# A change to a kernel

A Trainium2 kernel in raw Bass. Each change is traced through the code before it is run; then its result is given, and at the end why.

## The inputs

From the reference program:

~~~python
D_MODEL = 1024
BATCH = 1
SEQ = 256
DEPTH = 2
CHUNK = 128
N_SGU_GROUPS = 8
SGU_WIDTH = D_MODEL
SGU_GROUP = SGU_WIDTH // N_SGU_GROUPS
DIFF_HEAD_DIM = 64
N_DIFF_HEADS = D_MODEL // (2 * DIFF_HEAD_DIM)
DIFF_QK_WIDTH = N_DIFF_HEADS * 2 * DIFF_HEAD_DIM
DIFF_V_WIDTH = N_DIFF_HEADS * 2 * DIFF_HEAD_DIM
Q_BLOCK = 128
ROPE_THETA = 10000.0
N_BRANCH = 2
IN_WIDTH = 2 * SGU_WIDTH + 2 * DIFF_QK_WIDTH + DIFF_V_WIDTH + N_BRANCH * D_MODEL
SPLITS = [SGU_WIDTH, 2 * SGU_WIDTH, 2 * SGU_WIDTH + DIFF_QK_WIDTH,
          2 * SGU_WIDTH + 2 * DIFF_QK_WIDTH,
          2 * SGU_WIDTH + 2 * DIFF_QK_WIDTH + DIFF_V_WIDTH]
D_FF = 2816
ALPHA = (2.0 * DEPTH) ** 0.25
BETA = (8.0 * DEPTH) ** -0.25
LN_EPS = 1e-5
CHUNK_2 = 64
HEAD_DIM = 64
NORM_EPS = 1e-6
D_RWKV = D_MODEL // 2
N_RWKV_HEADS = D_RWKV // HEAD_DIM
D_CONV = D_MODEL // 2
CONV_WIDTH = 31
LORA_DECAY = 64
LORA_ICLR = 64
LORA_GATE = 128
GN_EPS = 1e-5 * HEAD_DIM
CONV_LN_EPS = 1e-5
N_C_LAYERS = DEPTH // 2
def setup_inputs(seed=0):
    out = dict(first_inputs(seed))
    for name, value in second_inputs(seed + 1).items():
        if name != "x":
            out[name + "_2"] = value
    return out
def setup_inputs(seed=0):
    import zlib
    import numpy as np
    out = dict(_drawn_inputs(seed))
    spreads = {}
    factors = {'gate_b': 8.0,
     'sgu_ln_g': 8.0,
     'sgu_ln_b': 8.0,
     'sgu_b': 8.0,
     'diff_ln_g': 8.0,
     'a_lnx_g_2': 4.812,
     'a_lnx_b_2': 3.525,
     'b_ln_g_2': 3.396,
     'b_ln_b_2': 3.613,
     'c_q_norm_g_2': 7.673,
     'c_k_norm_g_2': 8.0}
    for name, (base, spread) in spreads.items():
        noise = np.random.default_rng([zlib.crc32(name.encode()), seed]).standard_normal(out[name].shape)
        drawn = base * np.exp(spread * noise) if base else spread * noise
        out[name] = __import__('jax').numpy.asarray(drawn.astype(out[name].dtype))
    for name, factor in factors.items():
        out[name] = (out[name] * factor).astype(out[name].dtype)
    return out
~~~

## The kernel

This version passes the check below. Parts that the changes do not touch are left out, as marked.

~~~python
import math
from contextlib import ExitStack, contextmanager
import numpy as np
import concourse.bass as bass
import concourse.mybir as mybir
P = 128
T = 256
TB = T // P
D = 1024
KT = D // P
FF = 2816
STEP = 256
STEPS = FF // STEP
DEPTH = 2
HALF = 512
# ... lines 16 to 37 left out
class Counts:
# ... lines 39 to 41 left out
    def so_far(self, name):
        v = self.seen.get(name, 0)
        for i, per_pass in self.loops:
            if per_pass.get(name, 0):
                v = i * per_pass[name] + v
        return v
    def count(self, name, k=1):
        self.seen[name] = self.seen.get(name, 0) + k
    def next(self, name, k=1):
        self.count(name, k)
        return self.so_far(name)
# ... lines 53 to 55 left out
    def loop(self, n, which):
        per_pass = PER_PASS.get(which, {})
        before = dict(self.seen)
        self.hold()
        with self.engine.Fori(0, n) as i:
            self.loops.append((i, per_pass))
            yield i
            self.loops.pop()
        grew = {k: v - before.get(k, 0) for k, v in self.seen.items() if v != before.get(k, 0)}
        assert grew == per_pass, (which, grew)
        for k, v in grew.items():
# ... lines 67 to 76 stand in the diff
        "norm_gains_2", "ffn_w_gate_2", "ffn_w_up_2", "ffn_w_down_2", "a_w_in_2", "a_shift_mu_2",
        "a_decay_up_2", "a_decay_base_2", "a_iclr_up_2", "a_iclr_base_2", "a_gate_up_2", "a_k_k_2", "a_k_a_2",
        "a_r_k_2", "a_lnx_g_2", "a_lnx_b_2", "b_conv_w_2", "b_conv_b_2", "b_ln_g_2", "b_ln_b_2", "ab_w_out_2",
        "c_w_in_2", "c_forget_bias_2", "c_q_norm_g_2", "c_k_norm_g_2", "c_w_out_2")
def program(nc, a, out):
    f32, f32r, bf16 = mybir.dt.float32, mybir.dt.float32r, mybir.dt.bfloat16
    ACT = mybir.ActivationFunctionType
    ALU = mybir.AluOpType
    X = mybir.AxisListType.X
    ds = bass.ds
    ctx = ExitStack()
    ctx.enter_context(nc.allow_non_contiguous_dma("small parameters"))
    def sb(name, shape, dt=f32):
        return ctx.enter_context(nc.sbuf_tensor(name, shape, dt))
    arena_at = -(-nc.sbuf_base // 32) * 32
    arena = sb("arena", [P, 15360])
    assert nc.sbuf_base == arena_at + 4 * 15360
    wf = [sb(f"wf{s}", [P, UNIT])[:, :] for s in range(4)]
# ... lines 95 to 102 stand in the diff
    hT_at = -(-nc.sbuf_base // 32) * 32
    hTh = [sb("hTh", [P, 2, T], f32r)]
    hTl = [sb("hTl", [P, 2, T], f32r)]
    assert nc.sbuf_base == hT_at + 2 * 4 * 2 * T
    hid = sb("hid", [P, TB, STEP])
    sil = sb("sil", [P, TB, STEP])
    gains = sb("gains", [P, 2, D])
    ident = sb("ident", [P, P])
    mhalf = sb("mhalf", [P, P + 1])
    scale = mhalf[:, P:P + 1]
    stats = sb("stats", [P, 2, 6])
    mv = sb("mv", [P, TB, 2])
    ve = sb("ve", [P, TB])
    rstd = sb("rstd", [P, TB])
    ssq = sb("ssq", [P, 4])
    bank = [ctx.enter_context(nc.psum_tensor(f"bank{i}", [P, HALF], f32)) for i in range(8)]
# ... lines 119 to 131 left out
    for s, (f_at, h_at, l_at) in enumerate(((4096, 6144, 8192), (0, 10240, 12288)), 4):
        wf.append(part(f_at, UNIT))
        wh.append(over(f"wh{s}", h_at, UNIT)[:, :])
        wl.append(over(f"wl{s}", l_at, UNIT)[:, :])
    hTh.append(over("hTh1", 2048, 2, T))
    hTl.append(over("hTl1", 2560, 2, T))
# ... lines 138 to 146 left out
    rope1 = hid[:, :, :].rearrange("p b n -> p (b n)")
    rope2 = sil[:, :, :].rearrange("p b n -> p (b n)")
    qh, kh = ([t[:, w, :] for t in (hid, sil)] for w in range(2))
# ... lines 150 to 162 left out
    lam_c = part(14984, 4)
    laminit = part(14988, DEPTH, 2)
    dgain = part(14992, P)
    negm_f, identb_f = part(15120, P), part(15248, 64)
    negm_wide, identb = negm_f.bitcast(bf16), identb_f.bitcast(bf16)
    negm = negm_wide[:, P:T]
    names = []
    def new(*ns):
        names.extend(ns)
# ... lines 172 to 178 stand in the diff
    new("rope", "rope_tr", "qk_ready")
    new("s_ready0", "s_ready1", "smax", "e_ready", "a_ready", "a_tr", "aT_ready", "o_ready", "o_out")
    new("o_sq", "hb_ready", "gate_on", "m_ready", "lam_e", "lam_s", "qh_ready", "out_st")
    new("sq", "x_new", "done", "head_var", "head_rstd", "c_ld", "sel_ready", "fsq", "fabs", "fln", "cumT_ready", "eT1_tr", "eT1_ready")
    new("mu_ld", "ab_ld", "late_ld", "q_ready", "prev0_ld", "prev1_ld", "lmix", "lora_ready", "lora_tr", "loraT_ready", "ups_mm", "za_ready")
    new("sag_ready", "g_ready", "cum_mm", "exp_ready", "tot_mm", "tot_ready", "kk_ready", "kk_sq", "k_new", "ab_ready", "rk_ready")
    new("cw_tr", "cw_ready", "glu_ready", "glu_tr", "gluT_ready", "conv_done", "convT", "conv_n", "yb_ready", "v_in")
    new("rows_tr", "rows_ready", "gram_mm", "gram_ready", "n_ready", "turned", "z_mm", "zp_ready", "d_mm", "d_ready", "dt_mm", "dt_ready")
    new("w_mm", "w_ready", "u_mm", "u_ready", "s_mm", "state_in", "y_mm", "yc_ready", "yc_sq", "ya_ready")
    new("made", "rk_made", "bonus_done", "post_made")
    SEM = {n: ctx.enter_context(nc.semaphore(n)) for n in names}
# ... lines 190 to 226 left out
    lora_up = hid[:, :, :].rearrange("p b n -> p (b n)")
    gate_up = sil[:, :, :].rearrange("p b n -> p (b n)")
# ... lines 229 to 240 left out
    N_t, D_t, DT_t, Z_t = ([wf[s][:, g * HALF:(g + 1) * HALF].rearrange("p (a t) -> p a t", a=4) for g in range(4)]
                           for s in range(4))
    rows_T = [nc.alloc_sbuf_tensor_at(f"rows_T{b}", [P, 4, 4, P], f32, offset=xT_at + 4 * KT * T * b) for b in range(TB)]
# ... lines 244 to 256 left out
    fsq_k = [fgate[:, b, HALF:D] for b in range(TB)]
# ... lines 258 to 261 left out
    cumh, cuml = hTh[0][0:FOX, 0, :], hTl[0][0:FOX, 0, :]
# ... lines 263 to 265 left out
    fabs = hid.rearrange("p b n -> p (b n)")[0:FOX, 0:T]
# ... lines 267 to 269 left out
    selr = wh[5][0:FOX, :].rearrange("p (a t) -> p a t", a=FOX)
    fsq = (rope1, rope2)
    @block.sync
    def _(sp):
        c = Counts(sp, SEM["held"])
        def load(s, *pieces):
            sp.wait_ge(SEM[f"lo{s}"], c.so_far(f"lo{s}"))
            c.count(f"lo{s}")
            for dst, src in pieces:
                sp.dma_start(dst, src).then_inc(SEM[f"ld{s}"], 16)
        def rows(w):
            return w.rearrange("(k p) n -> p k n", p=P)
        def up_unit(w1, w3, j, s, h):
            dst = wf[s].rearrange("p (k n) -> p k n", k=4)
            load(s, *((dst[:, :, m * STEP:(m + 1) * STEP],
                       rows(w)[:, 4 * h:4 * h + 4, ds(j * STEP, STEP)]) for m, w in enumerate((w1, w3))))
        def up(w1, w3, j, s):
            for h in range(2):
                up_unit(w1, w3, j, s + h, h)
        def down(w2, j, s=2):
            load(s, (wf[s].rearrange("p (k n) -> p k n", k=2), rows(w2[ds(j * STEP, STEP), :])))
        def half_panel(w, col, s, h):
            load(s, (wf[s].rearrange("p (k n) -> p k n", k=4), rows(w)[:, 4 * h:4 * h + 4, ds(col, HALF)]))
# ... lines 293 to 295 left out
        def ffn(w1, w3, w2, led=False):
# ... lines 297 to 306 left out
        sp.dma_start(ident[:, :], a["c_ident"]).then_inc(SEM["const_ld"], 16)
# ... lines 308 to 360 left out
    def _(pool):
# ... lines 362 to 365 left out
        def power(dst, src, n, got, to):
            pool.wait_ge(SEM[got], c.next(got))
            pool.tensor_tensor(dst, src, mhalf[:, 0:n], ALU.pow).then_inc(SEM[to], 1)
# ... lines 369 to 379 left out
        for l in range(DEPTH):
# ... lines 381 to 385 left out
            for dst, src in ((sgu_gb[:, 0, :], bcast_row(a["sgu_ln_g"][l:l + 1, :], D)),
# ... lines 387 to 391 left out
                pool.dma_start(dst, src).then_inc(SEM["sgu_ld"], 16)
# ... lines 393 to 420 left out
        for dst, src in ((mu_lora, bcast_row(mu[0:1, 1536:1792], LORA)), (mu_k, bcast_row(mu[0:1, RW:2 * RW], RW)),
                         (decay_base, bcast_row(a["a_decay_base_2"], RW))):
            pool.dma_start(dst, src).then_inc(SEM["mu_ld"], 16)
# ... lines 424 to 429 left out
        for dst, src in ((lora_up[0:64, :], a["a_decay_up_2"][0]),
                         (lora_up[64:128, :], a["a_iclr_up_2"][0])):
            pool.dma_start(dst, src).then_inc(SEM["ab_ld"], 16)
        pool.wait_ge(SEM["pool"], c.next("pool"))
        def shift(dst, src, got):
            pool.wait_ge(SEM["q_ready"], c.next("q_ready"))
            pool.dma_start(dst[1:P, :, :], src[0:P - 1, :, :]).then_inc(SEM[got], 16)
            pool.dma_start(dst[0:1, 1, :], src[P - 1:P, 0, :]).then_inc(SEM[got], 16)
        shift(lora_p, lora_q, "prev0_ld")
        for dst, src in ((gate_up, a["a_gate_up_2"][0]), (k_a, bcast_row(a["a_k_a_2"], RW)),
                         (iclr_base, bcast_row(a["a_iclr_base_2"], RW))):
            pool.dma_start(dst, src).then_inc(SEM["ab_ld"], 16)
        shift(kp, kq, "prev1_ld")
        for dst, src in ((convw_rows[0:31, :], a["b_conv_w_2"][0]), (convw_rows[31:32, :], a["b_conv_b_2"]),
                         (mu_r, bcast_row(mu[0:1, 0:RW], RW))):
            pool.dma_start(dst, src).then_inc(SEM["ab_ld"], 16)
# ... lines 446 to 450 left out
        for dst, src in ((r_k, bcast_row(a["a_r_k_2"].rearrange("o h n -> o (h n)"), RW)),
                         (conv_g, bcast_row(a["b_ln_g_2"], RW)), (conv_b, bcast_row(a["b_ln_b_2"], RW)),
                         (lnx_g, bcast_row(a["a_lnx_g_2"], RW)), (lnx_b, bcast_row(a["a_lnx_b_2"], RW))):
            pool.dma_start(dst, src).then_inc(SEM["late_ld"], 16)
        shift(kp, kq, "prev0_ld")
        shift(kp, kq, "prev1_ld")
        def product(dst, s0, s1, op=ALU.mult):
            pool.tensor_tensor(dst, s0, s1, op).then_inc(SEM["made"], 1)
            pool.wait_ge(SEM["made"], c.next("made"))
        pool.wait_ge(SEM["ab_ld"], c.next("ab_ld", 16 * 9))
        for g in range(4):
            pool.wait_ge(SEM["gram_ready"], c.next("gram_ready"))
            pool.tensor_tensor(N_t[g], N_t[g], four(ident[:, :]), ALU.add).then_inc(SEM["n_ready"], 1)
# ... lines 464 to 472 left out
        product(r_t, r_t, both(lnx_b), ALU.add)
# ... lines 474 to 486 left out
        for dst, src in loads:
            pool.dma_start(dst, src).then_inc(SEM["c_ld"], 16)
# ... lines 489 to 505 left out
    def _(act):
        c = Counts(act, SEM["held"])
        def prep(s, dmas=1):
            act.wait_ge(SEM[f"ld{s}"], c.next(f"ld{s}", 16 * dmas))
            act.wait_ge(SEM[f"used{s}"], c.so_far(f"used{s}"))
            c.count(f"used{s}")
            act.activation(wh[s], wf[s], ACT.Copy).then_inc(SEM[f"hi{s}"], 1)
        def take_x(b, banks=(6, 7)):
            for r in range(2):
                act.wait_ge(SEM["tr"], c.next("tr"))
                act.activation(xTh[:, 4 * r:4 * r + 4, b * P:(b + 1) * P],
                               bank[banks[r]][:, :].rearrange("p (k t) -> p k t", k=4), ACT.Copy).then_inc(SEM["xt_hi"], 1)
        def silu(b, bk):
            act.activation(sil[:, b, :], bank[bk][:, 0:STEP], ACT.Silu).then_inc(SEM["h_silu"], 1)
        def first_up(b, bk):
            act.wait_ge(SEM["up"], c.next("up"))
            silu(b, bk)
        def take_hidden(b, i):
            act.wait_ge(SEM["ht_tr"], c.next("ht_tr"))
            act.activation(hTh[i][:, :, b * P:(b + 1) * P],
                           bank[6][:, :].rearrange("p (k t) -> p k t", k=2)[:, :, b * P:(b + 1) * P], ACT.Copy)\
               .then_inc(SEM["ht_hi"], 1)
        def square_sum(b):
            if b == 0:
                act.wait_ge(SEM["half"], c.next("half"))
            else:
                act.wait_ge(SEM["used3"], c.so_far("used3"))
            for h in range(2):
                act.activation(y[:, b, h * HALF:(h + 1) * HALF], bank[2 * b + h][:, :], ACT.Square,
# ... lines 535 to 539 left out
        def ffn(before, after):
# ... lines 541 to 548 left out
            first_up(0, 5)
            take_x(1)
            take_hidden(0, 0)
            act.wait_ge(SEM["used5"], c.so_far("used5"))
            silu(1, 4)
            take_hidden(1, 1)
            prep(0, 2)
            act.wait_ge(SEM["used1"], c.so_far("used1"))
            silu(1, 5)
            take_hidden(1, 0)
# ... lines 559 to 574 stand in the diff
            first_up(0, 4)
            take_hidden(0, 1)
            if after:
                prep(5, lead)
            if not after or norm[0]:
                square_sum(0)
            else:
                c.count("half")
            if after:
                prep(0, lead)
                if norm[1]:
                    new_square_sum(0)
            act.wait_ge(SEM["used1"], c.so_far("used1"))
            silu(1, 5)
# ... lines 589 to 600 left out
        def out_of_mixer(norm):
            if norm[0]:
                square_sum(0)
            else:
                c.count("half")
# ... lines 606 to 618 left out
        for dst, src in ((mhalf[:, :], a["c_mhalf"]), (cs, a["c_rope"]), (tri, a["c_tri"]), (laminit, a["c_laminit"]),
                         (negm_f, a["c_negm"]), (identb_f, a["c_identb"])):
            act.dma_start(dst, src).then_inc(SEM["const_ld"], 16)
# ... lines 622 to 626 left out
        for l in range(DEPTH):
            ffn(LN, (1, LN))
            into_mixer(LN)
            def to_uv(i, p):
                return lambda b, t: act.activation(uv[:, i, b, p * HALF:(p + 1) * HALF], t, ACT.Gelu)
# ... lines 632 to 640 left out
            def take_panel(n):
                for b in range(TB):
                    act.wait_ge(SEM["rope_tr"], c.next("rope_tr"))
                    act.activation(qkT[:, n // 2, 4 * (n % 2):4 * (n % 2) + 4, b * P:(b + 1) * P],
                                   bank[6 + b][:, :].rearrange("p (h t) -> p h t", h=4), ACT.Copy,
# ... lines 646 to 651 left out
            evac(3, 1, lambda b, t: act.activation(val[:, b, 0:HALF], t, ACT.Copy))
            take_panel(3)
            preps(1)
            evac(1, 0, lambda b, t: act.activation(val[:, b, HALF:D], t, ACT.Copy))
            preps(0)
            def exps(h):
# ... lines 658 to 660 left out
                for j in range(4):
                    at = slice(0, P) if j < 2 else slice(P, P + T)
                    act.activation(e_t[:, j % 2, at], bank[score_banks[h % 2][j % 2]][:, at], ACT.Exp, bias=att[:, j:j + 1],
                                   accum_out=att[:, 4 + j:5 + j]).then_inc(SEM["e_ready"], 1)
            def take_turned():
                act.wait_ge(SEM["a_tr"], c.next("a_tr"))
                act.activation(aT, bank[6][:, 0:384].rearrange("p (k t) -> p k t", k=3), ACT.Copy).then_inc(SEM["aT_ready"], 1)
            def take_output(h):
# ... lines 669 to 674 left out
                act.activation(y[:, :, h * P:(h + 1) * P], bank[7][:, 0:T].rearrange("p (b e) -> p b e", b=TB), ACT.Copy)\
# ... lines 676 to 725 left out
        act.activation(loraT, bank[4][:, :].rearrange("p (w t) -> p w t", w=2), ACT.Copy).then_inc(SEM["loraT_ready"], 1)
# ... lines 727 to 732 left out
        act.activation(convw, bank[5][:, 0:P].rearrange("p (c j) -> p c j", c=4), ACT.Copy).then_inc(SEM["cw_ready"], 1)
        prep(2)
        def lora_out(b):
# ... lines 736 to 739 left out
            act.activation(g_t[:, b, :], bank[4][:, :], ACT.Copy).then_inc(SEM["g_ready"], 1)
        lora_out(0)
        act.wait_ge(SEM["used0"], c.so_far("used0"))
# ... lines 743 to 756 left out
        for b in range(TB):
            act.wait_ge(SEM["glu_tr"], c.next("glu_tr"))
            act.activation(gluT[:, :, CONV - 1 + b * P:CONV - 1 + (b + 1) * P],
                           bank[6 + b][:, :].rearrange("p (c t) -> p c t", c=4), ACT.Copy).then_inc(SEM["gluT_ready"], 1)
# ... lines 761 to 764 left out
        def take_rows(g, w):
            act.wait_ge(SEM["rows_tr"], c.next("rows_tr"))
            q = 2 * (g % 2)
            act.activation(rows_T[g // 2][:, q:q + 2, w:4:2, :],
                           bank[4 + g][:, :].rearrange("p (q w t) -> p q w t", q=2, w=2), ACT.Copy).then_inc(SEM["rows_ready"], 1)
        def copied(dst, g, at, got, to):
            act.wait_ge(SEM[got], c.next(got))
            act.activation(dst[g], bank[at + g % 2][:, :].rearrange("p (a t) -> p a t", a=4), ACT.Copy).then_inc(SEM[to], 1)
        def taken(dst, b, bk, got, to):
            act.wait_ge(SEM[got], c.next(got))
            act.activation(dst[:, b, :], bank[bk][:, :], ACT.Copy).then_inc(SEM[to], 1)
# ... lines 776 to 789 left out
        def silu_conv(b):
            act.wait_ge(SEM["conv_n"], c.next("conv_n"))
            act.activation(y_conv[:, b, :], y_conv[:, b, :], ACT.Silu).then_inc(SEM["yb_ready"], 1)
# ... lines 793 to 809 left out
        def norm_in(s, at, half, squares=fsq):
# ... lines 811 to 815 left out
            for b in range(TB):
                act.activation(squares[b], y[:, b, half * HALF:(half + 1) * HALF], ACT.Square).then_inc(SEM["fsq"], 1)
        def take_heads(w, half, banks=(6, 7)):
# ... lines 819 to 848 left out
        act.activation(wh[4][:, 0:KT * FOX], wf[4][:, 0:KT * FOX], ACT.Copy).then_inc(SEM["hi4"], 1)
# ... lines 850 to 903 left out
    def _(dve):
        c = Counts(dve, SEM["held"])
        def low(s):
            dve.wait_ge(SEM[f"hi{s}"], c.next(f"hi{s}"))
            c.count(f"used{s}")
            c.count(f"lo{s}")
            dve.tensor_tensor(wl[s], wf[s], wh[s].bitcast(f32), ALU.subtract).then_inc(SEM[f"lo{s}"], 1)
# ... lines 911 to 916 left out
        def take_x(b, banks=(6, 7)):
            for r in range(2):
                dve.wait_ge(SEM["xt_hi"], c.next("xt_hi"))
                at = slice(4 * r, 4 * r + 4), slice(b * P, (b + 1) * P)
                dve.tensor_tensor(xTl[:, at[0], at[1]], bank[banks[r]][:, :].rearrange("p (k t) -> p k t", k=4),
                                  xTh[:, at[0], at[1]].bitcast(f32), ALU.subtract).then_inc(SEM["xt_ready"], 1)
        def gated(b, bk, half):
            dve.wait_ge(SEM["h_silu"], c.next("h_silu"))
            return dve.scalar_tensor_tensor(hid[:, b, :], sil[:, b, :], half, bank[bk][:, STEP:2 * STEP], ALU.mult, ALU.mult)
        def take_hidden(b, i):
            dve.wait_ge(SEM["ht_hi"], c.next("ht_hi"))
            at = slice(b * P, (b + 1) * P)
            dve.tensor_tensor(hTl[i][:, :, at], bank[6][:, :].rearrange("p (k t) -> p k t", k=2)[:, :, at],
                              hTh[i][:, :, at].bitcast(f32), ALU.subtract).then_inc(SEM["ht_ready"], 1)
        def summed(b):
            if b == 0:
                dve.wait_ge(SEM["half"], c.next("half"))
            else:
                dve.wait_ge(SEM["used3"], c.so_far("used3"))
        def moments(src, b):
            for h in range(2):
                ins = dve.bn_stats(stats[:, h, :], src[:, b, h * HALF:(h + 1) * HALF])
# ... lines 939 to 941 left out
            dve.tensor_scalar(ve[:, b:b + 1], mv[:, b, 1:2], LN_EPS, None, ALU.add).then_inc(SEM["var"], 1)
        def normalise(dst, src, gb, b, to):
            settle(dve.scalar_tensor_tensor(src[:, b, :], src[:, b, :], mv[:, b, 0:1], gb[:, 0, :], ALU.subtract, ALU.mult))
            dve.wait_ge(SEM["rstd"], c.next("rstd"))
            dve.scalar_tensor_tensor(dst[:, b, :], src[:, b, :], rstd[:, b:b + 1], gb[:, 1, :], ALU.mult, ALU.add)\
# ... lines 947 to 950 left out
        def pre_var(b):
            dve.wait_ge(SEM["sq"], c.next("sq"))
            dve.tensor_scalar(ve[:, b:b + 1], ssq[:, 2 * b:2 * b + 1], 1.0 / D, RMS_EPS, ALU.mult, ALU.add)\
# ... lines 954 to 958 left out
        class LayerNorm:
            def __init__(self, then_rms=False):
                self.then_rms, self.last, self.to_rms = then_rms, False, then_rms
            def variance(self, b):
                summed(b)
                for h in range(2):
                    at = slice(h * HALF, (h + 1) * HALF)
                    ins = dve.scalar_tensor_tensor(y[:, b, at], x[:, b, at], ALPHA, bank[2 * b + h][:, :], ALU.mult, ALU.add)
# ... lines 967 to 977 left out
        class RmsNorm:
            def __init__(self, factor, last=False):
                self.factor, self.last, self.to_rms = factor, last, not last
            def variance(self, b):
                if b == 0:
                    c.count("half")
                dve.wait_ge(SEM["sq"], c.next("sq", 2))
                settle(dve.tensor_tensor(ssq[:, 2 * b:2 * b + 1], ssq[:, 2 * b:2 * b + 1], ssq[:, 2 * b + 1:2 * b + 2], ALU.add))
                dve.tensor_scalar(ve[:, b:b + 1], ssq[:, 2 * b:2 * b + 1], 1.0 / (D * self.factor ** 2),
                                  RMS_EPS / self.factor ** 2, ALU.mult, ALU.add).then_inc(SEM["var"], 1)
            def scaled(self, b):
                gains_in(b)
                dve.wait_ge(SEM["rstd"], c.next("rstd"))
                for h in range(2):
                    at = slice(h * HALF, (h + 1) * HALF)
# ... lines 993 to 995 left out
                dve.tensor_tensor(x[:, b, :], x[:, b, :], y[:, b, :], ALU.add).then_inc(SEM["done" if self.last else "x_new"], 1)
# ... lines 997 to 1002 left out
        def ffn(before, after, half):
# ... lines 1004 to 1006 left out
            if before and before.to_rms:
                low(1)
                before.pre_variance(1)
                gated(0, 4, half).then_inc(SEM["h_ready"], 1)
                before.pre_scaled(1)
            else:
                gated(0, 4, half).then_inc(SEM["h_ready"], 1)
                low(1)
            take_hidden(0, 1)
            low(2)
            gated(0, 5, half).then_inc(SEM["h_ready"], 1)
            take_x(1)
            take_hidden(0, 0)
            gated(1, 4, half).then_inc(SEM["h_ready"], 1)
            take_hidden(1, 1)
            low(0)
            gated(1, 5, half).then_inc(SEM["h_ready"], 1)
            take_hidden(1, 0)
# ... lines 1025 to 1040 stand in the diff
                low(4)
                low(5)
            after.variance(0)
            after.scaled(0)
            after.pre_variance(0)
            gated(1, 5, half).then_inc(SEM["h_ready"], 1)
            after.pre_scaled(0)
            take_hidden(1, 1)
            if not after.last:
                low(0)
# ... lines 1051 to 1073 left out
        for l in range(DEPTH):
            ln = LayerNorm()
            ffn(norm, ln, 0.5)
# ... lines 1077 to 1093 left out
            dve.tensor_reduce(lam_c[:, 0:2], lam4[:, :, 0, :], X, ALU.add).then_inc(SEM["lam_s"], 1)
            for n in range(4):
                p, at = n % 2, 1 - n % 2
                dve.wait_ge(SEM[f"used{2 * at + 1}"], c.so_far(f"used{2 * at + 1}"))
                for b in range(TB):
# ... lines 1099 to 1112 left out
                    dve.tensor_tensor(y[:, b, p * HALF:(p + 1) * HALF], rope1, rope2, ALU.add).then_inc(SEM["rope"], 1)
# ... lines 1114 to 1116 left out
            settle(dve.tensor_tensor(lam_c[:, 2:3], lam_c[:, 1:2], lam_c[:, 0:1], ALU.subtract))
            settle(dve.tensor_tensor(lam_c[:, 2:3], lam_c[:, 2:3], laminit[:, l, 0:1], ALU.subtract))
# ... lines 1119 to 1123 left out
            def spatial(b):
                dve.wait_ge(SEM["sgu_mm"], c.next("sgu_mm"))
                for g in range(GROUPS):
                    at = slice(g * P, (g + 1) * P)
                    ins = dve.scalar_tensor_tensor(u_t[:, b, at], bank[4 + 2 * b + g // 4][:, (g % 4) * P:(g % 4 + 1) * P],
                                                   sgu_bT[:, g:g + 1], u_t[:, b, at], ALU.add, ALU.mult)
# ... lines 1130 to 1137 left out
            def maxima(h):
                dve.wait_ge(SEM[f"s_ready{h % 2}"], c.next(f"s_ready{h % 2}"))
                for j in range(4):
                    at = slice(0, P) if j < 2 else slice(P, P + T)
                    ins = dve.tensor_reduce(att[:, j:j + 1], bank[score_banks[h % 2][j % 2]][:, at], X, ALU.max, negate=True)
                ins.then_inc(SEM["smax"], 1)
            def combine():
# ... lines 1145 to 1151 left out
                dve.scalar_tensor_tensor(a_t[:, 0:P], e_t[:, 0, 0:P], att[:, 8:9], e_t[:, 1, 0:P], ALU.mult, ALU.add)
                dve.scalar_tensor_tensor(a_t[:, P:P + T], e_t[:, 0, P:P + T], att[:, 10:11], e_t[:, 1, P:P + T],
                                         ALU.mult, ALU.add).then_inc(SEM["a_ready"], 1)
# ... lines 1155 to 1176 left out
            dve.tensor_scalar(oss, oss, 1.0 / P, LN_EPS, ALU.mult, ALU.add).then_inc(SEM["head_var"], 1)
# ... lines 1178 to 1187 left out
            def gate_out(br, p, b):
                if b:
                    dve.wait_ge(SEM[f"used{2 * p + 1}"], c.so_far(f"used{2 * p + 1}"))
                else:
                    dve.wait_ge(SEM["pb"], c.next("pb"))
# ... lines 1193 to 1199 left out
            def mixed(b):
                dve.tensor_tensor(gate[0][:, b, :], gate[0][:, b, :], gate[1][:, b, :], ALU.add).then_inc(SEM["m_ready"], 1)
# ... lines 1202 to 1265 left out
        def lora_in(b):
            dve.wait_ge(SEM["ups_mm"], c.next("ups_mm", 2))
            c.count("ups_mm")
            dve.tensor_tensor(sig[:, b, :], bank[6][:, :], decay_base, ALU.add).then_inc(SEM["za_ready"], 1)
            dve.tensor_tensor(beta[:, b, :], bank[7][:, :], iclr_base, ALU.add).then_inc(SEM["za_ready"], 1)
# ... lines 1271 to 1287 left out
        dve.scalar_tensor_tensor(k_new, kq, 1.0, k_new, ALU.add, ALU.mult).then_inc(SEM["k_new"], 1)
# ... lines 1289 to 1306 left out
        def masked(dst, bk, mask, got, to):
            dve.wait_ge(SEM[got], c.next(got))
            dve.tensor_tensor(dst, bank[bk][:, :].rearrange("p (a t) -> p a t", a=4), four(mask), ALU.mult).then_inc(SEM[to], 1)
# ... lines 1310 to 1336 left out
        dve.wait_ge(SEM["lo1"], c.so_far("lo1"))
# ... lines 1338 to 1345 left out
        dve.tensor_reduce(bonus, r_t.rearrange("p b (h n) -> p (b h) n", n=HD), X, ALU.add).then_inc(SEM["bonus_done"], 1)
# ... lines 1347 to 1368 left out
        def centred(b):
# ... lines 1370 to 1373 left out
            dve.tensor_tensor(heads(y_rwkv[:, b, :]), heads(bank[2 * b][:, :]), per_head(s), ALU.add).then_inc(SEM["yc_ready"], 1)
        def spread(b):
# ... lines 1376 to 1378 left out
            dve.tensor_scalar(s, s, 1.0 / HD, GN_EPS, ALU.mult, ALU.add).then_inc(SEM["head_var"], 1)
        def gated_y(b):
# ... lines 1381 to 1384 left out
            dve.tensor_tensor(t, t, r_t[:, b, :], ALU.add).then_inc(SEM["ya_ready"], 1)
        def conv_stats(b):
# ... lines 1387 to 1389 left out
            dve.tensor_scalar(ve[:, b:b + 1], mv[:, b, 1:2], LN_EPS, None, ALU.add).then_inc(SEM["var"], 1)
# ... lines 1391 to 1414 left out
        def head_squares(squares=fsq):
            for b in range(TB):
                dve.wait_ge(SEM["fsq"], c.next("fsq"))
                settle(dve.tensor_reduce(fss[:, b, :], squares[b].rearrange("p (h d) -> p h d", d=HD), X, ALU.add))
                dve.tensor_scalar(fss[:, b, :], fss[:, b, :], 1.0 / HD, RMS_EPS, ALU.mult, ALU.add).then_inc(SEM["head_var"], 1)
# ... lines 1420 to 1428 left out
        def half_x(b, r, bk):
            dve.wait_ge(SEM["xt_hi"], c.next("xt_hi"))
            at = slice(4 * r, 4 * r + 4), slice(b * P, (b + 1) * P)
            dve.tensor_tensor(xTl[:, at[0], at[1]], bank[bk][:, :].rearrange("p (k t) -> p k t", k=4),
                              xTh[:, at[0], at[1]].bitcast(f32), ALU.subtract).then_inc(SEM["xt_ready"], 1)
# ... lines 1434 to 1464 left out
        dve.tensor_tensor(wl[4][:, at], wf[4][:, at], wh[4][:, at].bitcast(f32), ALU.subtract).then_inc(SEM["lo4"], 1)
# ... lines 1466 to 1473 left out
        dve.tensor_scalar(flog, bank[1][0:FOX, 0:T], fbias, None, ALU.add).then_inc(SEM["gen1"], 1)
# ... lines 1475 to 1541 left out
        ffn(full, last, 1.0)
# ... lines 1543 to 1545 left out
    def _(pe):
# ... lines 1547 to 1551 left out
        def tile(s, k, q, b, o):
            r = slice(q * HALF, (q + 1) * HALF)
            t = slice(b * P, (b + 1) * P)
            return three(o, xTh[:, k, t], xTl[:, k, t], wh[s][:, r], wl[s][:, r], k == 0, k == KT - 1)
# ... lines 1556 to 1563 left out
        def whole_unit(s, h, outs):
            pe.wait_ge(SEM[f"lo{s}"], c.next(f"lo{s}"))
            for q in range(4):
                for b in range(TB):
                    ins = tile(s, 4 * h + q, q, b, outs[b])
            ins.then_inc(SEM[f"used{s}"], 1)
# ... lines 1570 to 1575 left out
        def panel(pair, at):
            free(at)
            for h in range(2):
                whole_unit(2 * pair + h, h, outs(at))
        def x_in():
            pe.wait_ge(SEM["xt_ready"], c.next("xt_ready"))
        def turn(b, src, ready, banks=(6, 7)):
            if ready:
                pe.wait_ge(SEM[ready], c.next(ready))
            for r in range(2):
                for q in range(4):
                    k = 4 * r + q
                    ins = pe.transpose(bank[banks[r]][:, q * P:(q + 1) * P],
                                       src(b, k) if callable(src) else src[:, b, k * P:(k + 1) * P], ident[:, :])
                ins.then_inc(SEM["tr"], 1)
        def hidden(b):
            pe.wait_ge(SEM["h_ready"], c.next("h_ready"))
            for k in range(2):
                ins = pe.transpose(bank[6][:, k * T + b * P:k * T + (b + 1) * P], hid[:, b, k * P:(k + 1) * P], ident[:, :])
            ins.then_inc(SEM["ht_tr"], 1)
        def down(s, i, b, ks, first=False, last=False):
            t = slice(b * P, (b + 1) * P)
            for k in ks:
                for n in range(2):
                    r = slice(k * D + n * HALF, k * D + (n + 1) * HALF)
                    ins = three(bank[2 * b + n][:, :], hTh[i][:, k, t], hTl[i][:, k, t], wh[s][:, r], wl[s][:, r],
                                first and k == 0, last and k == 1)
            return ins
        def ffn(src, ready, nxt):
# ... lines 1605 to 1607 left out
            ins.then_inc(SEM["up"], 1)
            unit(0, 0, 0, bank[5][:, :])
            hidden(0)
            unit(1, 1, 0, bank[5][:, :]).then_inc(SEM["up"], 1)
            pe.wait_ge(SEM["ht_ready"], c.next("ht_ready"))
            turn(1, src, ready)
            pe.wait_ge(SEM["lo2"], c.next("lo2"))
            down(2, 1, 0, (0, 1), first=True)
            x_in()
            unit(4, 0, 1, bank[4][:, :])
            hidden(0)
            x_in()
            unit(5, 1, 1, bank[4][:, :])
            unit(0, 0, 1, bank[5][:, :])
            hidden(1)
            unit(1, 1, 1, bank[5][:, :])
# ... lines 1624 to 1642 stand in the diff
            pe.wait_ge(SEM["ht_ready"], c.next("ht_ready"))
            pe.wait_ge(SEM["lo2"], c.next("lo2"))
            down(2, 0, 0, (0,))
            hidden(0)
            down(2, 0, 0, (1,))
            pe.wait_ge(SEM["ht_ready"], c.next("ht_ready"))
            pe.wait_ge(SEM["lo3"], c.next("lo3"))
            down(3, 1, 0, (0, 1), last=True).then_inc(SEM["half"], 1)
            for h in range(2):
                unit(h, h, 1, bank[5][:, :])
            down(2, 0, 1, (0,))
            hidden(1)
            down(2, 0, 1, (1,)).then_inc(SEM["used2"], 1)
            if nxt is not None:
                turn(0, nxt, "x_ready", (4, 7))
            pe.wait_ge(SEM["ht_ready"], c.next("ht_ready"))
            down(3, 1, 1, (0, 1), last=True).then_inc(SEM["used3"], 1)
# ... lines 1660 to 1680 left out
        def turn_panel(n):
            for b in range(TB):
# ... lines 1683 to 1685 left out
                for q in range(4):
                    ins = pe.transpose(bank[6 + b][:, q * P:(q + 1) * P],
                                       y[:, b, (n % 2) * HALF + q * P:(n % 2) * HALF + (q + 1) * P], ident[:, :])
# ... lines 1689 to 1691 left out
        for l in range(DEPTH):
            ffn(x, "x_ready" if l else None, x)
# ... lines 1694 to 1701 left out
            for r in range(2):
                for q in range(4):
                    ins = pe.transpose(bank[4 + r][:, q * P:(q + 1) * P], sgu_w[:, 4 * r + q, :], ident[:, :])
# ... lines 1705 to 1720 left out
            whole_unit(2, 0, outs(0))
            pe.wait_ge(SEM["ha_ready"], c.next("ha_ready", 2))
            pe.wait_ge(SEM["gen1"], c.so_far("gen1"))
            def scores(h):
                q = h % 2
                for at, t, n in ((0, slice(0, P), P), (P, slice(P, T), T)):
# ... lines 1727 to 1729 left out
                    for m in range(2):
                        f = slice(m * HD, (m + 1) * HD)
                        ins = pe.matmul(o[m], qkT[f, 0, h, t], qkT[f, 1, h, 0:n], start=False, stop=True)
                ins.then_inc(SEM[f"s_ready{q}"], 1)
            def turn_weights():
                pe.wait_ge(SEM["a_ready"], c.next("a_ready"))
                for j in range(3):
                    ins = pe.transpose(bank[6][:, j * P:(j + 1) * P], a_t[:, j * P:(j + 1) * P], ident[:, :])
# ... lines 1738 to 1746 left out
            def half_panel(p, b):
                for h in range(2):
                    ins = unit(2 * p + h, h, b, bank[2 * b + p][:, :])
                if b == 0:
                    ins.then_inc(SEM["pb"], 1)
            scores(0)
            whole_unit(3, 1, outs(0))
            for h, s in ((1, 0), (2, 1), (3, 2), (4, 3), (5, 2)):
# ... lines 1755 to 1758 left out
                whole_unit(s, 1 - h % 2, outs(0))
# ... lines 1760 to 1789 left out
            unit(1, 1, 0, bank[0][:, :]).then_inc(SEM["pb"], 1)
# ... lines 1791 to 1806 left out
            ins.then_inc(SEM["half"], 1)
# ... lines 1808 to 1835 left out
        pe.wait_ge(SEM["lo0"], c.next("lo0"))
# ... lines 1837 to 1841 left out
        ins.then_inc(SEM["used0"], 1)
# ... lines 1843 to 1987 left out
        def second_exit(src, ready):
# ... lines 1989 to 1998 left out
            ins.then_inc(SEM["half"], 1)
# ... lines 2000 to 2006 left out
        def turn_heads(half, banks=(6, 7)):
# ... lines 2008 to 2122 left out
        unit(3, 1, 0, bank[0][:, :]).then_inc(SEM["half"], 1)
# ... lines 2124 to 2142 left out
    before, up_to = r[:, None] < r[None, :], r[:, None] <= r[None, :]
# ... lines 2144 to 2175 left out
~~~

## The check

Each version is built for the chip and then run in the instruction-level simulator with its race detector on. The run must end, and the outputs must be finite and agree with the reference within bounds. A version can fail by a data race, a semaphore race, a deadlock, NaN or inf, wrong values, a read of memory that it has not written, or a refusal by the build. The simulator fills memory that was never written with NaN and refuses most reads of bytes that still belong to an earlier tile.

## Change 1, to the kernel above

~~~diff
--- before.py
+++ after.py
@@ -67,10 +67,10 @@
             self.seen[k] = before.get(k, 0) + n * v
 PER_PASS = {
     "sp ffn": {"lo0": 1, "lo1": 1, "lo2": 1},
-    "act ffn": {"ld0": 32, "used0": 1, "ld1": 32, "used1": 1, "ht_tr": 1, "ld2": 16, "used2": 1},
-    "dve ffn": {"hi0": 1, "used0": 1, "lo0": 1, "hi1": 1, "used1": 1, "lo1": 1, "h_silu": 2, "ht_hi": 1, "hi2": 1, "used2": 1,
-        "lo2": 1},
-    "pe ffn": {"lo0": 1, "lo1": 1, "h_ready": 1, "ht_ready": 1, "lo2": 1},
+    "act ffn": {"ld0": 64, "used0": 2, "ld1": 64, "used1": 2, "up": 4, "g_sum": 4, "h_ready": 4, "ld2": 32, "used2": 2},
+    "dve ffn": {"hi0": 2, "used0": 2, "lo0": 2, "hi1": 2, "used1": 2, "lo1": 2, "up": 4, "h_silu": 4, "ht_hi": 4, "hi2": 2, "used2": 2,
+        "lo2": 2},
+    "pe ffn": {"lo0": 2, "lo1": 2, "h_ready": 4, "ht_ready": 4, "lo2": 2},
 }
 USED = ("x", "w_in", "gate_b", "sgu_ln_g", "sgu_ln_b", "sgu_w", "sgu_b", "lam", "diff_ln_g", "w_branch", "w_out",
         "ffn_w1", "ffn_w3", "ffn_w2", "ln_g", "ln_b",
@@ -95,8 +95,8 @@
     wh = [sb(f"wh{s}", [P, UNIT], f32r)[:, :] for s in range(4)]
     wl = [sb(f"wl{s}", [P, UNIT], f32r)[:, :] for s in range(4)]
     xT_at = -(-nc.sbuf_base // 32) * 32
-    xTh = sb("xTh", [P, KT, T], f32r)
-    xTl = sb("xTl", [P, KT, T], f32r)
+    xT = sb("xT", [P, 2, KT, T], f32r)
+    xTh, xTl = xT[:, 0, :, :], xT[:, 1, :, :]
     assert nc.sbuf_base == xT_at + 2 * 4 * KT * T
     x = sb("x", [P, TB, D])
     y = sb("y", [P, TB, D])
@@ -172,7 +172,7 @@
     new("held", "const_ld", "half", "pre_var", "pre_rstd")
     for s in range(SLOTS):
         new(f"ld{s}", f"hi{s}", f"lo{s}", f"used{s}")
-    new("up", "pb", "h_silu", "h_ready", "ht_tr", "ht_hi", "ht_ready")
+    new("up", "g_sum", "pb", "h_silu", "h_ready", "ht_tr", "ht_hi", "ht_ready")
     new("tr", "xt_hi", "xt_ready", "x_ready", "gen0", "gen1")
     new("var", "rstd", "gains_ld", "dve", "act", "pool")
     new("sgu_ld", "v_ready", "sgw_tr", "sgw_ready", "sgu_mm", "ha_ready")
@@ -559,16 +559,19 @@
             prep(1, 2)
             prep(2)
             prep(3)
-            with c.loop(STEPS - 3, "act ffn"):
-                prep(0, 2)
-                act.wait_ge(SEM["used1"], c.so_far("used1"))
-                for b in range(TB):
-                    silu(b, 4 + b)
-                prep(1, 2)
-                act.wait_ge(SEM["ht_tr"], c.next("ht_tr"))
-                act.activation(hTh[0][:, :, :], bank[6][:, :].rearrange("p (k t) -> p k t", k=2), ACT.Copy)\
-                   .then_inc(SEM["ht_hi"], 1)
-                prep(2)
+            c.count("h_ready", 4)
+            with c.loop((STEPS - 3) // 2, "act ffn"):
+                for i in (1, 0):
+                    prep(0, 2)
+                    c.count("up", 2)
+                    for k in range(2):
+                        act.wait_ge(SEM["g_sum"], c.next("g_sum"))
+                        act.activation(sil[:, k, :], sil[:, k, :], ACT.Silu).then_inc(SEM["h_silu"], 1)
+                        act.wait_ge(SEM["h_ready"], c.next("h_ready"))
+                        act.activation(hTh[i][:, k, :], hid[:, k, :], ACT.Copy).then_inc(SEM["ht_hi"], 1)
+                    prep(1, 2)
+                    prep(2)
+            c.count("h_ready", 2)
             if after:
                 lead, norm = after
                 prep(4, lead)
@@ -1025,16 +1028,33 @@
             low(1)
             low(2)
             low(3)
-            with c.loop(STEPS - 3, "dve ffn"):
-                low(0)
-                for b in range(TB):
-                    ins = gated(b, 4 + b, half)
-                ins.then_inc(SEM["h_ready"], 1)
-                low(1)
+            def halves(dst, bk):
+                return dve.tensor_reduce(dst, bank[bk][:, :].rearrange("p (w t) -> p t w", w=2), X, ALU.add)
+            def turned_sums(k):
+                dve.wait_ge(SEM["up"], c.next("up"))
+                halves(hid[:, k, :], 5 + 2 * k)
+                halves(sil[:, k, :], 4 + 2 * k).then_inc(SEM["g_sum"], 1)
+            def turned_gate(k):
+                dve.wait_ge(SEM["h_silu"], c.next("h_silu"))
+                dve.scalar_tensor_tensor(hid[:, k, :], sil[:, k, :], half, hid[:, k, :], ALU.mult, ALU.mult)\
+                   .then_inc(SEM["h_ready"], 1)
+            def turned_low(k, i):
                 dve.wait_ge(SEM["ht_hi"], c.next("ht_hi"))
-                dve.tensor_tensor(hTl[0][:, :, :], bank[6][:, :].rearrange("p (k t) -> p k t", k=2),
-                                  hTh[0][:, :, :].bitcast(f32), ALU.subtract).then_inc(SEM["ht_ready"], 1)
-                low(2)
+                dve.tensor_tensor(hTl[i][:, k, :], hid[:, k, :], hTh[i][:, k, :].bitcast(f32), ALU.subtract)\
+                   .then_inc(SEM["ht_ready"], 1)
+            c.count("up", 2)
+            with c.loop((STEPS - 3) // 2, "dve ffn"):
+                for i in (1, 0):
+                    low(0)
+                    turned_sums(0)
+                    turned_gate(0)
+                    turned_sums(1)
+                    turned_low(0, i)
+                    turned_gate(1)
+                    turned_low(1, i)
+                    low(1)
+                    low(2)
+            c.count("up")
             gated(0, 4, half).then_inc(SEM["h_ready"], 1)
             take_hidden(0, 1)
             if not after.last:
@@ -1624,19 +1644,32 @@
             pe.wait_ge(SEM["ht_ready"], c.next("ht_ready", 2))
             down(2, 1, 1, (0, 1), first=True).then_inc(SEM["used2"], 1)
             hidden(1)
-            with c.loop(STEPS - 3, "pe ffn"):
-                for h in range(2):
-                    whole_unit(h, h, [bank[4][:, :], bank[5][:, :]])
-                pe.wait_ge(SEM["ht_ready"], c.next("ht_ready"))
-                pe.wait_ge(SEM["lo2"], c.next("lo2"))
-                for b in range(TB):
-                    ins = down(2, 0, b, (0, 1))
-                ins.then_inc(SEM["used2"], 1)
-                pe.wait_ge(SEM["h_ready"], c.next("h_ready"))
-                for k in range(2):
+            def turned_up(h, k):
+                for q in range(4):
+                    for m in range(2):
+                        r = slice(q * HALF + m * STEP + k * P, q * HALF + m * STEP + (k + 1) * P)
+                        bk = bank[4 + 2 * k + m]
+                        pe.matmul(bk[:, :].rearrange("p (w t) -> p w t", w=2), wh[h][:, r], xT[:, :, 4 * h + q, :],
+                                  start=h == 0 and q == 0, stop=False)
+                        ins = pe.matmul(bk[:, 0:T], wl[h][:, r], xTh[:, 4 * h + q, :], start=False, stop=h == 1 and q == 3)
+                return ins
+            with c.loop((STEPS - 3) // 2, "pe ffn"):
+                for i in (0, 1):
+                    pe.wait_ge(SEM["lo0"], c.next("lo0"))
+                    pe.wait_ge(SEM["ht_ready"], c.so_far("ht_ready"))
+                    turned_up(0, 0)
+                    pe.wait_ge(SEM["ht_ready"], c.next("ht_ready"))
+                    turned_up(0, 1).then_inc(SEM["used0"], 1)
+                    pe.wait_ge(SEM["lo1"], c.next("lo1"))
+                    turned_up(1, 0).then_inc(SEM["up"], 1)
+                    turned_up(1, 1).then_inc(SEM["up"], 1)
+                    c.count("ht_ready")
+                    c.count("h_ready", 2)
+                    pe.wait_ge(SEM["lo2"], c.next("lo2"))
                     for b in range(TB):
-                        ins = pe.transpose(bank[6][:, k * T + b * P:k * T + (b + 1) * P], hid[:, b, k * P:(k + 1) * P], ident[:, :])
-                ins.then_inc(SEM["ht_tr"], 1)
+                        ins = down(2, i, b, (0, 1))
+                    ins.then_inc(SEM["used2"], 1)
+            pe.wait_ge(SEM["ht_ready"], c.so_far("ht_ready"))
             for h in range(2):
                 ins = unit(h, h, 0, bank[4][:, :])
             ins.then_inc(SEM["up"], 1)
~~~

### Trace

1. The diff, in order.
- `PER_PASS`: act, dve and pe constants are restated for a loop of `(STEPS - 3) // 2` trips with two steps each. sp is unchanged.
- `xT` is one `[P, 2, KT, T]` tensor; `xTh` and `xTl` become views of it.
- `g_sum` is a new semaphore.
- Act loop: per step `prep(0, 2)`, two in-place silus on `sil[:, k, :]`, two copies of `hid[:, k, :]` into `hTh[i]`, then `prep(1, 2)` and `prep(2)`. `h_ready` is counted by 4 before and 2 after.
- Dve loop: `low(0)`, PSUM half sums into `hid` and `sil` from banks 4 to 7, gate, low part into `hTl[i]`, `low(1)`, `low(2)`. `up` is counted by 2 before and 1 after.
- Pe loop: `turned_up` into banks 4+2k+m, waits on `lo0`, `ht_ready`, `lo1`, `lo2`, then `down(2, i, b, ...)`. The transposes through bank 6 and `ht_tr` go, and a `ht_ready` wait is added after the loop.

2. Trip counts. STEPS = 2816/256 = 11, so sp runs STEPS - 2 = 9 trips with one of each `lo`. The others run (11-3)//2 = 4 trips of two steps, 8 steps. Act per pass: `ld0` 2·32 = 64, `used0` 2, `ld1` 64, `used1` 2, `up` 4, `g_sum` 4, `h_ready` 4, `ld2` 32, `used2` 2. Dve: `up` 4, `h_silu` 4, `ht_hi` 4 and two of each slot count. Pe: `lo0`, `lo1`, `lo2` 2 each, `h_ready` 4, `ht_ready` 2·(1+1) = 4. The assertion `grew == per_pass` holds for all three.

3. `xT` layout. The two old tensors were adjacent, 4·8·256 = 8192 bytes each; the new one covers 16384 bytes, so `xT_at + 2 * 4 * KT * T` still holds. `xT[:, :, 4*h+q, :]` is `[P, 2, 256]`, 512 moving columns, and the output is 512 fp32, exactly one 2 KiB bank, which the Trainium skill's PSUM page allows for one matmul. Operands are f32r on both sides.

4. Do the products add to the right thing? Columns 0:256 gather wh·xh + wl·xh, and columns 256:512 gather wh·xl. The only `start` is at h=0, q=0, on a write covering the whole bank; later ones accumulate. `halves` adds both parts. The column range q·512 + m·256 + k·128 matches the load layout, m=0 being w1 (gate) and m=1 being w3. Dve sends bank 5+2k to `hid` and 4+2k to `sil`, so gate and up are not swapped. Each reduce has one PSUM input. The stop flag lands only on columns 0:256 of the bank; on the chip that flag has no observable effect.

5. Bank reuse on entry. The printed prologue makes four `h_ready` and four `ht_ready`; pe has counted `ht_ready` up to 3 (`next` 1, then `next(…, 2)`). Banks 4 and 5 were last read by `gated(1, 5)`, and the `hidden(1)` before the loop waits for `h_ready` 4. Bank 6 is read by `take_hidden(1, 0)`, and pe waits for `ht_ready` 4 before `turned_up(0, 1)`. Bank 7 was freed through `x_in`. No conflict there.

6. Reuse inside. After the first half-trip pe stands at `ht_ready` 5. It waits for 5 before rewriting banks 4 and 5, and 6 before banks 6 and 7. Dve makes 5 with `turned_low(0, 1)`, well after `turned_sums(0)`, and 6 with `turned_low(1, 1)`, after `turned_sums(1)`. The values carry on by 2 per step in later trips.

7. `hTh[i]` alternation. Step 2 writes index 1 (act and dve run `(1, 0)`) while pe reads index 0 from step 1 (pe runs `(0, 1)`). Step 3 writes index 0; the step 1 `down` lies before step 3's `up` on pe, whose matmuls complete in program order. The write cannot overtake the read.

8. Same-engine read after write on dve: `halves(hid…)` has no semaphore, yet `turned_gate` reads it. Between them lie `halves(sil…)` with `g_sum`, act's silu and the wait on `h_silu`. Queue order plus that wait closes it. `turned_low` is similarly behind `h_ready` and `ht_hi`.

9. Removed block on pe: `whole_unit(h, h, …)` for h = 0, 1. Its waits were `lo0` and `lo1`; both are present again. Its increment was `ins.then_inc(SEM[f"used{s}"], 1)`, so `used0` and `used1` rose once per step. Now `turned_up(0, 1).then_inc(SEM["used0"], 1)` replaces the first. For slot 1 the lines are `turned_up(1, 0).then_inc(SEM["up"], 1)` and `turned_up(1, 1).then_inc(SEM["up"], 1)`. Neither raises `used1`, and the body of `turned_up` carries no increment.

10. Does anything still wait on it? Act's `prep(1, 2)` runs `act.wait_ge(SEM["used1"], c.so_far("used1"))` and then counts one. Relative to this ffn's start, the slot 1 preparations before the loop are for steps 1 and 2, so in the first half-trip the wait asks for base + 2. Step 1's use raised the semaphore once before the loop (`silu(1, 5)` leans on that same `used1`). Step 2's use, `turned_up(1, …)`, raises nothing. The value stays at base + 1.

11. Could another engine supply it? Dve's `low` only calls `c.count(f"used{s}")` and increments `lo`. The whole pe loop body is printed, and its increments are `used0`, `up` and `used2`. The next slot 1 use outside, `unit(h, h, …)`, comes after all four trips.

12. Consequence with values. Act stops in the first trip at `prep(1, 2)`, so step 3's `hi1` never comes. Dve finishes `turned_low(1, 1)` and stops in `low(1)` on `hi1`. Pe does the step 1 `down`, enters the second half, passes `lo0`, `ht_ready` 5 and 6 and `used0`, then stops at `pe.wait_ge(SEM["lo1"], …)`. Sp stops once its loads need later `lo1` values. These form a closed cycle, needing no particular timing.

13. Others on the way: `prep(0, 2)` waits for step 2's `used0`, which pe does give, and the silu/gate/copy handshake of act and dve interleaves without blocking. Hence nothing fails before the first `prep(1, 2)`.

14. Weighing. Arithmetic, banks, buffer alternation and counts come out consistent on the printed lines. The lost `used1` increment is met in the first trip of the first ffn, on every schedule. The forecast is a hang.

Verdict before the run: it deadlocks (chance of passing: 3 in 100).

### Result

The version deadlocked.

~~~text
DeadlockException: Deadlock detected!
simulate(): machine quiescent with 45 timeline(s) still parked — deadlock:
  core 0 I-1127: parked on SemWait { wait: SyncWait { sync_type: semaphore, id: 112, ant_name: Some("used1"), wait_mode: sem_ge_reg, wait_value: None, wait_reg: Some("Activation_tmp_1103") }, receive_overhead_ns: 8 }
  core 0 I-14617: parked on SemWait { wait: SyncWait { sync_type: semaphore, id: 111, ant_name: Some("lo1"), wait_mode: sem_ge_reg, wait_value: None, wait_reg: Some("SP_tmp_105") }, receive_overhead_ns: 0 }
  core 0 I-3327: parked on SemWait { wait: SyncWait { sync_type: semaphore, id: 110, ant_name: Some("hi1"), wait_mode: sem_ge_reg, wait_value: None, wait_reg: Some("DVE_tmp_3298") }, receive_overhead_ns: 7 }
  core 0 I-6448: parked on SemWait { wait: SyncWait { sync_type: semaphore, id: 111, ant_name: Some("lo1"), wait_mode: sem_ge_reg, wait_value: None, wait_reg: Some("PE_tmp_6406") }, receive_overhead_ns: 29 }
[cut]
~~~

## Trying a fix

Steps 9 and 10 found it: I-1127 is the Activation wait on used1 in prep(1, 2), which turned_up(1, 1) never raises. DVE's hi1 wait (I-3327) and the lo1 waits of SP (I-14617) and PE (I-6448) follow; the rest is cut.

~~~diff
--- before.py
+++ after.py
@@ -1669,5 +1669,5 @@
                     for b in range(TB):
                         ins = down(2, i, b, (0, 1))
-                    ins.then_inc(SEM["used2"], 1)
+                        ins.then_inc(SEM["used2" if b else "used1"], 1)
             pe.wait_ge(SEM["ht_ready"], c.so_far("ht_ready"))
             for h in range(2):
~~~

The first block's down now raises used1 once per step, behind both turned_up(1, ...) calls on the same in-order engine, and the second block's down still raises used2. No matmul gets two increments and no count changes. Its lo2 wait depends only on the previous step, so no cycle arises. Remaining risks are a detector that wants the signal on the slot's own reader, and faults the hang hid, such as the half-bank stop flag. Chance of passing: 84 in 100.

The patched version passed the check.

The run confirms that one `used1` per step ends the deadlock; the patched version was not run on a chip. The patch cures the fault but adds more order than needed: `prep(1, 2)` now also waits for PE's `lo2` wait and the first block's `down`. The increment could sit on `turned_up(1, 1)`, with DVE's second sum waiting on `used1` and the `up` counts lowered.

## Why change 1 failed

The rule comes from the code: each slot 1 use owes one `used1`, because `prep` waits for every use counted so far before it refills `wh[1]`. Before the change, `whole_unit` paid it inside the helper, on the last matmul that reads the slot, so the loop body never had to name it.

A chip would hang too (not run): the Trainium skill's page on debugging hangs names unsatisfiable semaphore waits as a cause.

The trace in hindsight. The forecast was right, and by the real cause. Steps 9 and 10 decided it, and step 12's four stops match the four printed waits. Recounted: 4 trips of two steps, `up` 4 and `ht_ready` 4 per pass, 16384 bytes for `xT`. The base values in steps 5 and 10 lean partly on prologue lines left out; the message prints registers, not values, so it does not confirm them. The patched version keeps the layout, bank reuse and `hTh[i]` alternation of steps 3 to 7, which supports those closures in the simulator only.

To carry over. When a loop body replaces a helper that ended in an increment of a slot's release semaphore, list every such increment the helper made and find each in the new body. A per-pass table that checks only an engine's own waits and counts does not show that the producer pays.
